# A change to a kernel

A Trainium2 kernel in raw Bass. Each change is traced through the code before it is run; then its result is given, and at the end why.

## The inputs

From the reference program:

~~~python
D_MODEL = 1024
BATCH = 1
SEQ = 256
DEPTH = 2
CHUNK = 64
N_MIXERS = 2
N_ATTN_LAYERS = (DEPTH + 1) // 2
N_REC_LAYERS = DEPTH // 2
N_HEADS = 16
HEAD_DIM = D_MODEL // N_HEADS
LEFT_CHUNKS = 8
BAND_CHUNKS = LEFT_CHUNKS + 1
BAND = BAND_CHUNKS * CHUNK
MAX_REL_DIST = 128
N_REL = 2 * MAX_REL_DIST + 1
NEG_INF = -1e30
D_RNN = D_MODEL
N_RG_BLOCKS = 8
RG_BLOCK = D_RNN // N_RG_BLOCKS
CONV_WIDTH = 4
RG_C = 8.0
D_FF = 4 * D_MODEL
RMS_EPS = 1e-6
N_A = DEPTH // 2
N_B = DEPTH - N_A
PLE_DIM = 256
RWKV_HEAD = 64
RWKV_HEADS = D_MODEL // RWKV_HEAD
DECAY_LORA = 64
ICLR_LORA = 64
GN_EPS = 64e-5
DIFF_HEAD = 64
DIFF_HEADS = D_MODEL // (2 * DIFF_HEAD)
ROPE_DIMS = DIFF_HEAD // 4
ROPE_THETA = 500000.0
Q_BLOCK = 128
NORM_EPS = 1e-6
SUBLN_EPS = 1e-5
_drawn_inputs = setup_inputs
def setup_inputs(seed=0):
    out = dict(first_inputs(seed))
    for name, value in second_inputs(seed + 1).items():
        if name != "x":
            out[name + "_2"] = value
    return out
def setup_inputs(seed=0):
    import zlib
    import numpy as np
    out = dict(_drawn_inputs(seed))
    spreads = {}
    factors = {'rec_b_ga': 8.0,
     'rec_b_gx': 8.0,
     'norm_post_2': 3.445,
     'a_lnx_g_2': 4.387,
     'a_lnx_b_2': 3.594,
     'kv_norm_2': 4.99,
     'b_subln_2': 6.981,
     'ple_norm_2': 3.707}
    for name, (base, spread) in spreads.items():
        noise = np.random.default_rng([zlib.crc32(name.encode()), seed]).standard_normal(out[name].shape)
        drawn = base * np.exp(spread * noise) if base else spread * noise
        out[name] = jnp.asarray(drawn.astype(out[name].dtype))
    for name, factor in factors.items():
        out[name] = (out[name] * factor).astype(out[name].dtype)
    return out
~~~

## The kernel

This version passes the check below. Parts that the changes do not touch are left out, as marked.

~~~python
from contextlib import ExitStack
import numpy as np
import concourse.bass as bass
from concourse import mybir
ALU = mybir.AluOpType
ACT = mybir.ActivationFunctionType
F32 = mybir.dt.float32
F32R = mybir.dt.float32r
AX = mybir.AxisListType
P = 128
SEQ, D = 256, 1024
NT, KT = SEQ // P, D // P
HALF = 512
HEADS, HD = 16, 64
EPS = 1e-6
PIECE = 1024
RING = 8
W_QKV, W_O, W_MLP0, W_REC, W_RO, W_MLP1 = 0, 6, 8, 24, 29, 31
W_RKVG, W_OUT_A, W_PLE0, W_KVQG, W_OUT_B, W_PLE1, W_TILES = 47, 55, 57, 60, 68, 70, 73
REC = ["x0", "x1", "x2", "x3", "x4", "x5", "g0", "x6", "x7", "g1", "y0", "y1", "g2", "g3", "y2", "y3", "y4", "y5", "y6", "y7"]
# ... lines 21 to 28 stand in the diff
    SPLITS.append(SPLITS[-1] + (_m not in PLAIN_PIECES))
COLS = ["norm_mix0", "norm_mix1", "norm_mlp0", "norm_mlp1", "b_in_x", "b_in_y", "conv_w0", "conv_w1", "conv_w2",
        "conv_w3", "conv_b", "b_ga", "b_gx", "a_param", "norm_pre0", "norm_pre1", "kv_norm",
        "mu0", "mu1", "mu2", "mu3", "mu4", "mu5"]
# ... lines 33 to 36 left out
for _name, _n in (("ident", 128), ("tri_incl", 128), ("mask_x", 256), ("mask_a", 192), ("causal", 384),
# ... lines 38 to 67 left out
def build(nc, x, w, cols, rows, consts, relt, lora1, lora2, pT, lam, out):
    with ExitStack() as ctx:
        def sb(name, shape):
            return ctx.enter_context(nc.sbuf_tensor(name, shape, F32))
        def sem(name):
            return ctx.enter_context(nc.semaphore(name))
# ... lines 74 to 84 left out
        psum = ctx.enter_context(nc.psum_tensor("psum", [P, 8, HALF], F32))
        def C(name):
            a, n = CONSTS[name]
            return con[:, a:a + n]
# ... lines 89 to 117 left out
        S = 2048
        high_r = place_r("high_r", 12 * S, RING * PIECE)
        piece_landed = [sem(f"piece_landed{i}") for i in range(RING)]
        high_made, low_made, piece_used = sem("high_made"), sem("low_made"), sem("piece_used")
        x_landed = sem("x_landed")
        par_landed, con_landed = sem("par_landed"), sem("con_landed")
        row_landed = [sem(f"row_landed{i}") for i in range(5)]
        act_step, dve_step, pool_step = sem("act_step"), sem("dve_step"), sem("pool_step")
        stat_sum, stat_var, stat_root, rstd_ready = sem("stat_sum"), sem("stat_var"), sem("stat_root"), sem("rstd_ready")
        h_ready = sem("h_ready")
        xg_high, xg_low = sem("xg_high"), sem("xg_low")
        first_low = sem("first_low")
        tp_filled = sem("tp_filled")
        tp_act, tp_dve = sem("tp_act"), sem("tp_dve")
        out_stored = sem("out_stored")
        N_STATS = 12
        STAT = {i: n + 1 for n, i in enumerate((0, 1, 3, 6, 8, 9))}
        ss, var, root, rstd = little(2 * N_STATS), little(2 * N_STATS), little(2 * N_STATS), little(2 * N_STATS)
# ... lines 136 to 152 left out
        def hold_clock(bank, n, square=None):
            sq = ident if square is None else square
            for _ in range(n):
                nc.tensor.matmul(psum[:, bank, 0:P], sq, sq, start=True, stop=True)
        def pe_transposes(pe, inst, src, ready=None, blocks=range(4)):
# ... lines 158 to 168 left out
        def pe_transposes_of_tile(pe, inst, src, t, ready=None):
# ... lines 170 to 189 left out
        def evacuate_pair(eng, inst, i, dst, b):
# ... lines 191 to 193 left out
            if i % 2 == 0:
                nc.scalar.copy(dd, filling(g)).then_inc(tp_act, 1)
# ... lines 196 to 199 left out
        def evacuate(eng, inst, b, dst, gain=None):
# ... lines 201 to 249 left out
        qkv_act, qkv_dve = sem("qkv_act"), sem("qkv_dve")
        sc_done, sc_read, mx_ready, exp_done, pt_filled, pt_copied, pv_done, o_ready = (
            sem(n) for n in ("sc_done", "sc_read", "mx_ready", "exp_done", "pt_filled", "pt_copied", "pv_done", "o_ready"))
        bias_ready = [sem(f"bias_ready{i}") for i in range(2)]
        z_relu, zz_ready, z_high, z_low = sem("z_relu"), sem("zz_ready"), sem("z_high"), sem("z_low")
        mask_set = sem("mask_set")
        ones_set = sem("ones_set")
        x_read, y_read, xc_ready, gates_read, og_high, og_low = (
            sem(n) for n in ("x_read", "y_read", "xc_ready", "gates_read", "og_high", "og_low"))
        scan_done, cb_ready = sem("scan_done"), sem("cb_ready")
        xn_ready, pad_zero, decay_ready, decay_part, m2_ready, m_ready, g_ready = (
            sem(n) for n in ("xn_ready", "pad_zero", "decay_ready", "decay_part", "m2_ready", "m_ready", "g_ready"))
        lor_landed, lam_landed = sem("lor_landed"), sem("lam_landed")
        mix_ready, lora_filled, lora_out, lora2_filled, lora2_read, sig_ready, cum_filled, cum_prev, decays, last_filled, last_read = (
            sem(n) for n in ("mix_ready", "lora_filled", "lora_out", "lora2_filled", "lora2_read", "sig_ready",
                             "cum_filled", "cum_prev", "decays", "last_filled", "last_read"))
        proj_act, proj_dve, kk_raw, kk_sq, kk_var, kk_root, kk_unit, k_ready, beta_kap, khat, bonus = (
            sem(n) for n in ("proj_act", "proj_dve", "kk_raw", "kk_sq", "kk_var", "kk_root", "kk_unit", "k_ready",
                             "beta_kap", "khat", "bonus"))
        hg_ready, h_tile0 = sem("hg_ready"), sem("h_tile0")
        part_sq, part_gain, h_half, gate_gain = sem("part_sq"), sem("part_gain"), sem("h_half"), sem("gate_gain")
        core_filled, core_dve, core_act, core_pool = ([sem(f"{n}{b}") for b in range(2)] for n in
                                                      ("core_filled", "core_dve", "core_act", "core_pool"))
        state_filled, state_ready, ys_filled, y_sq, y_var, y_root, y_ready, bv_ready, y_cent = (
            sem(n) for n in ("state_filled", "state_ready", "ys_filled", "y_sq", "y_var", "y_root", "y_ready",
                             "bv_ready", "y_cent"))
        r_ready = sem("r_ready")
        ys_taken = sem("ys_taken")
        gate_act, ge_ready = sem("gate_act"), sem("ge_ready")
        kv_act, kv_dve, roped, lam_sum, lam_exp, comb_ready, o_act, o_sq, o_var, o_root, od_ready, o_taken, rd_ready, b_scaled = (
            sem(n) for n in ("kv_act", "kv_dve", "roped", "lam_sum", "lam_exp", "comb_ready", "o_act", "o_sq", "o_var",
                             "o_root", "od_ready", "o_taken", "rd_ready", "b_scaled"))
        lam_done, w2_part = sem("lam_done"), sem("w2_part")
        a_ready = sem("a_ready")
        gate_pass, h_token, xb_high_made, xb_low_made = (sem(n) for n in ("gate_pass", "h_token", "xb_high_made", "xb_low_made"))
        tail_sq, tail_var, tail_root = sem("tail_sq"), sem("tail_var"), sem("tail_root")
        qn, kn, vn = (view(i * S, NT, D) for i in (0, 1, 2))
        qT, kT = view(3 * S, KT, SEQ), view(4 * S, KT, SEQ)
        ones = view(0, P)
        on = view(5 * S, NT, D)
        bias = view(6 * S, HEADS, 384)
# ... lines 291 to 293 left out
        XH, XL, XBH, XBL = (shaped(place_r(name, at * S, S), (KT, SEQ)) for name, at in
                            (("x_high", 10), ("x_low", 11), ("xb_high", 6), ("xb_low", 7)))
        xT2, xTb2 = (XH, XL), (XBH, XBL)
        table_spot = little(1)
        def junk_at(i):
            return view((5 if i < 6 else 8) * S, NT, D)
        nmx = little(2 * 2 * HEADS).rearrange("p (h t) -> p h t", t=2)
        sums = little(2 * 2 * HEADS).rearrange("p (h t) -> p h t", t=2)
        rsum = little(2 * 2 * HEADS).rearrange("p (h t) -> p h t", t=2)
# ... lines 303 to 310 stand in the diff
        zh, zl = (shaped(place_r(name, at * S, S), (2, 4, SEQ)) for name, at in (("zz_high", 1), ("zz_low", 2)))
        def used_piece(eng, m):
            eng.wait_ge(piece_used, m + 1)
        def used(eng, n):
            used_piece(eng, 4 * n + 3)
        def piece_ready(pe, m):
            if m in PLAIN_PIECES:
# ... lines 318 to 326 left out
        def pe_piece(pe, n, i, bank, lhs):
            m = 4 * n + i
            for t in range(NT):
# ... lines 330 to 336 stand in the diff
                    for q, (a, b) in enumerate(pairs):
                        ins = nc.tensor.matmul(psum[:, bank + t, :], a, b, start=(k == 0 and q == 0),
                                               stop=(k == KT - 1 and q == len(pairs) - 1))
            ins.then_inc(piece_used, 1)
        def pe_piece_of_tile(pe, n, i, bank, lhs, t):
            m = 4 * n + i
            tt = slice(t * P, (t + 1) * P)
            for j in range(2):
                k = 2 * i + j
                pairs = parts([x_[:, k, tt] for x_ in lhs], (high(m, 2, HALF)[:, j, :], low(m, 2, HALF)[:, j, :]))
                for q, (a, b) in enumerate(pairs):
                    ins = nc.tensor.matmul(psum[:, bank + t, :], a, b, start=(k == 0 and q == 0), stop=(k == KT - 1 and q == 2))
            return ins
        def pe_chunk(pe, n, c, lhs, banks_free, ready=None):
            for i in range(4):
# ... lines 352 to 356 left out
                pe_piece(pe, n, i, 2 * (c % 2), lhs)
# ... lines 358 to 384 left out
        xn5 = view(4 * S, NT, D)
# ... lines 386 to 388 left out
        WORK = 23040
        MN = view(10 * S, KT, 5, 64)
        M_OF, N_OF = {1: 3, 2: 0}, {0: 1, 1: 4, 2: 2}
        GR = 8
        U = [view(WORK + 4096 * b, GR, 5, HD) for b in range(2)]
        OFF = [view(WORK + 4096 * b + 2560, 2, GR, HD) for b in range(2)]
        WU = [view(WORK + 4096 * b + 2560, GR, P) for b in range(2)]
        XX = [view(WORK + 4096 * b + 3584, GR, HD) for b in range(2)]
        HF = KT // 2
        Sg = [[None] + [view(at + 256 * g, HF, 64) for g in range(3)] for at in (WORK + 8192, WORK)]
        stmp = [view(at + 768, HF, 64) for at in (WORK + 8192, WORK)]
        STATE_BANK, YS_BANKS = [3, 4], [(3, 7), (5, 6)]
        xg = view(9 * S, KT, SEQ)
# ... lines 402 to 406 left out
        ge = view(5 * S, NT, D)
        pss = [little(4).rearrange("p (c t) -> p c t", c=2) for _ in range(4)]
        posted = view(6 * S, NT, D)
# ... lines 410 to 412 left out
        mixture = {"k": xm[0], "w": view(4 * S, KT, SEQ), "a": view(5 * S, KT, SEQ), "v": xm[0], "r": xm[1], "g": xg}
        hg = view(7 * S, NT, D)
# ... lines 415 to 417 left out
        def part_added(m, t, c):
            return (h_ready, 2 * m + 2) if (t, c) == (1, 1) else (h_tile0, 3 * m + 2 * t + c + 1)
        DVE_AT = {s_: i for i, s_ in enumerate(["x0", "x1", 1, 2, 3, 4, 5, 6, 7, 8, 9, 10, 11])}
# ... lines 421 to 426 stand in the diff
        ORDER.append((11, 1))
        def slot(fi, hh, t):
            return 4 * hh + 2 * fi + t
        def core_wait(eng, sems, table, pp, b, step):
            eng.wait_ge(sems[b], pp * len(table) + table[step] + 1)
        kD, vD, qD, gD = (view(i * S, NT, D) for i in (0, 1, 2, 3))
        kDT, qDT, oD, oD2 = view(4 * S, KT, SEQ), view(5 * S, KT, SEQ), view(6 * S, NT, D), view(7 * S, NT, D)
# ... lines 434 to 436 left out
        lamb = view(9 * S + 1536, 4, 64)
        lamp = view(9 * S + 1792, 2, 64)
        lams, lame, nlam = little(2), little(2), little(1)
# ... lines 440 to 447 stand in the diff
        LAM0 = 0.8 - 0.6 * float(np.exp(-0.3))
        rd = [little(4).rearrange("p (c t) -> p c t", c=2) for _ in range(2)]
        def mlp_order():
# ... lines 451 to 459 left out
        def project_act(act, c):
            dst, half = QKV[c]
            used(act, W_QKV + c)
            nc.scalar.activation(dst[:, 0, half * HALF:(half + 1) * HALF], psum[:, QKV_BANK[c], :], ACT.Copy,
                                 scale=rstd[:, 0:1]).then_inc(qkv_act, 1)
        def project_dve(dve, c):
            dst, half = QKV[c]
            used(dve, W_QKV + c)
            nc.vector.tensor_scalar(dst[:, 1, half * HALF:(half + 1) * HALF], psum[:, QKV_BANK[c] + 1, :],
                                    rstd[:, 1:2], None, ALU.mult).then_inc(qkv_dve, 1)
        def attention_act(act, split_until):
            for hh in range(HEADS + 1):
# ... lines 472 to 484 left out
                if hh >= 1:
# ... lines 486 to 489 left out
                    nc.scalar.copy(sbuf_pt[:, g % 2, :], psum[:, 6 + g % 2, 0:384]).then_inc(pt_copied, 1)
# ... lines 491 to 504 left out
        def head_outputs(dve, settle, g):
# ... lines 506 to 508 left out
            dst = on[:, :, 4 * g * HD:(4 * g + 4) * HD].rearrange("p t (h d) -> p h t d", d=HD)
            src = psum[:, O_BANK[g], :].rearrange("p (h t d) -> p h t d", t=NT, d=HD)
# ... lines 511 to 599 left out
        def _(pool):
# ... lines 601 to 615 left out
            def load_row(r):
                pool.dma_start(row[:, r % 5, :], bass.AP(rows.tensor, r * D, [[0, P], [1, D]])).then_inc(row_landed[r % 5], 16)
# ... lines 618 to 653 left out
            nc.gpsimd.tensor_tensor(bonus_v.rearrange("p t (h d) -> p t h d", d=HD), vN.rearrange("p t (h d) -> p t h d", d=HD),
                                    bon.unsqueeze(3).broadcast_to([P, NT, HEADS, HD]), ALU.mult).then_inc(bv_ready, 1)
            for pp in range(GROUPS):
                for b in range(2):
# ... lines 658 to 663 stand in the diff
                    pool.wait_ge(row_landed[lb % 5], 16 * (lb // 5 + 1))
                    nc.gpsimd.tensor_tensor(bonus_v, bonus_v, row[:, lb % 5, :].unsqueeze(1).broadcast_to([P, NT, D]),
                                            ALU.add).then_inc(bv_ready, 1)
            for i in range(4):
                u = slice(2 * i, 2 * i + 2)
                pool.wait_ge(xg_high, i + 1)
                nc.gpsimd.tensor_tensor(XBL[:, u, :], xg[:, u, :], read(XBH[:, u, :]), ALU.subtract).then_inc(xg_low, 1)
            low_until(4 * W_PLE0)
            used(pool, W_RKVG + 7)
# ... lines 673 to 677 left out
            cosb = C("cos").rearrange("p (t f) -> p t f", t=NT).unsqueeze(2).broadcast_to([P, NT, 8, 8])
            sinb = C("sin").rearrange("p (t f) -> p t f", t=NT).unsqueeze(2).broadcast_to([P, NT, 8, 8])
# ... lines 680 to 719 left out
        def _(act):
            engines["act"] = act
            steps = [0]
            def settle(ins):
                steps[0] += 1
                ins.then_inc(act_step, 1)
                act.wait_ge(act_step, steps[0])
            def moments(i, src=h, tiles_ready=None):
# ... lines 728 to 733 left out
                nc.scalar.activation(root[:, 2 * i:2 * i + 2], var[:, 2 * i:2 * i + 2], ACT.Sqrt).then_inc(stat_root, 1)
            made = [0]
            LAST = 4 * W_TILES
            def split_until(until):
                for m in range(made[0], min(until, LAST)):
                    if m not in PLAIN_PIECES:
# ... lines 740 to 742 left out
                        nc.scalar.copy(high(m), raw(m)).then_inc(high_made, 1)
# ... lines 744 to 777 left out
            def tail_roots(i, n, t, done):
                act.wait_ge(tail_var, done)
                nc.scalar.activation(of_tile(root, i, n, t), of_tile(var, i, n, t), ACT.Sqrt).then_inc(tail_root, 1)
# ... lines 781 to 841 left out
            def og_high_part(i):
                act.wait_ge(o_ready, 5 + i)
                u = slice(2 * i, 2 * i + 2)
                nc.scalar.copy(XBH[:, u, :], og[:, u, :]).then_inc(og_high, 1)
# ... lines 846 to 872 left out
            def projected(c, dst):
                used(act, W_RKVG + c)
                nc.scalar.copy(dst[:, :, (c % 2) * HALF:(c % 2 + 1) * HALF], pair_out(c)).then_inc(proj_act, 1)
# ... lines 876 to 885 left out
            nc.scalar.copy(lt[0:64, 1, :], psum[0:64, 5, 0:SEQ]).then_inc(lora_out, 1)
# ... lines 887 to 903 left out
            nc.scalar.copy(pc.rearrange("p f g -> p (f g)"), psum[:, 4, 0:32]).then_inc(last_read, 1)
            act.wait_ge(bonus, 2)
            projected(4, vN)
            for n, (inst, slots) in enumerate(TF):
# ... lines 908 to 915 left out
            def y_deviation(half):
                act.wait_ge(y_var, half + 1)
                u = slice(8 * half, 8 * half + 8)
# ... lines 919 to 924 stand in the diff
                        y_square(0)
                        y_deviation(0)
                    f0, B = 4 * pp + 2 * b, 4 * b
                    core_wait(act, core_filled, PE_AT, pp, b, s_)
                    eight = lambda k: psum[:, B + k, :].rearrange("p (q n) -> p q n", q=GR)
                    if s_ == 2:
                        act.wait_ge(core_pool[b], pp + 1)
                        nc.scalar.copy(U[b][:, :, 1, :], eight(1))
                        ins = nc.scalar.copy(U[b][:, :, 3, :], eight(3))
                    elif s_ == 3:
                        nc.scalar.copy(U[b][:, :, 1, :], eight(1))
                        ins = nc.scalar.copy(XX[b], eight(2))
                    elif s_ == 4:
                        ins = nc.scalar.copy(XX[b], eight(2))
                    elif s_ in (6, 8):
                        ins = nc.scalar.copy(XX[b], eight(1))
                    elif s_ == 10:
                        ins = nc.scalar.activation(WU[b][:, 0:4, :], psum[:, B + 1, :].rearrange("p (q n) -> p q n", q=4),
# ... lines 943 to 949 left out
                    if pp == 1 and b == 1 and s_ in (2, 4, 6, 8):
                        u = slice(2 * (s_ // 2 - 1), 2 * (s_ // 2))
                        nc.scalar.copy(XBH[:, u, :], xg[:, u, :]).then_inc(xg_high, 1)
            core_wait(act, core_filled, PE_AT, GROUPS - 1, 0, 11)
            core_wait(act, core_filled, PE_AT, GROUPS - 1, 1, 11)
# ... lines 955 to 967 left out
            def post_root(i):
                act.wait_ge(stat_var, STAT[i])
                nc.scalar.activation(root[:, 2 * i:2 * i + 2], var[:, 2 * i:2 * i + 2], ACT.Sqrt).then_inc(stat_root, 1)
# ... lines 971 to 981 left out
            def embed(i, tile, e_n, T):
# ... lines 983 to 992 left out
                for t in range(NT):
# ... lines 994 to 997 left out
                    nc.scalar.activation(ge[:, t, HALF:D], psum[:, 6 + t, :], ACT.Sigmoid).then_inc(gate_act, 1)
# ... lines 999 to 1022 left out
            def kvqg_act(c):
                dst, j = KVQG[c]
# ... lines 1025 to 1038 left out
            def heads_square(g):
                act.wait_ge(pv_done, HEADS + 4 * g + 4)
                dst = oD2[:, :, g * HALF:(g + 1) * HALF].rearrange("p t (h d) -> p h t d", d=P)
                src = psum[:, 2:4, :].rearrange("p b (h t d) -> p (b h) t d", h=2, t=NT)
                nc.scalar.activation(dst, src, ACT.Square).then_inc(o_sq, 1)
# ... lines 1044 to 1047 left out
            for hh in range(HEADS + 2):
# ... lines 1049 to 1068 left out
                if hh < HEADS:
                    act.wait_ge(mx_ready, HEADS + hh + 1)
# ... lines 1071 to 1080 left out
                if hh >= 3 and hh % 2 == 1:
                    g = (hh - 3) // 2
                    act.wait_ge(pt_filled, HEADS + g + 1)
                    if g >= 2:
                        act.wait_ge(pv_done, HEADS + g - 1)
                    nc.scalar.copy(pt2[:, g % 2, :], psum[:, 6 + g % 2, 0:384]).then_inc(pt_copied, 1)
# ... lines 1087 to 1094 left out
        def _(dve):
            engines["dve"] = dve
            steps = [0]
            def settle(ins):
                steps[0] += 1
                ins.then_inc(dve_step, 1)
                dve.wait_ge(dve_step, steps[0])
            def rms(i, n=D, eps=EPS):
# ... lines 1103 to 1106 left out
                nc.vector.reciprocal(rstd[:, 2 * i:2 * i + 2], root[:, 2 * i:2 * i + 2]).then_inc(rstd_ready, 1)
# ... lines 1108 to 1180 left out
            for t in range(NT):
# ... lines 1182 to 1186 left out
                nc.vector.tensor_scalar(var[:, k], ss[:, k], 1.0 / D, EPS, ALU.mult, ALU.add).then_inc(tail_var, 1)
# ... lines 1188 to 1190 left out
                nc.vector.tensor_scalar(xn[:, t, :], h[:, t, :], rstd[:, k], None, ALU.mult).then_inc(xn_ready, 1)
# ... lines 1192 to 1257 left out
            r4 = rstd[:, 8:10]
            for t in range(NT):
                for c in range(2):
                    hl = slice(c * HALF, (c + 1) * HALF)
                    add_part(t, c)
                    dve.wait_ge(*part_added(1, t, c))
                    nc.vector.tensor_tensor(hg[:, t, hl], h[:, t, hl], nf[:, hl], ALU.mult).then_inc(hg_ready, 1)
                dve.wait_ge(tail_sq, 4 + 4 * t + 4)
# ... lines 1266 to 1280 stand in the diff
                if name == "v":
                    used(dve, W_RKVG + 1)
                if name == "g":
# ... lines 1284 to 1306 left out
            for i, (dst, name) in enumerate(((sg, "w0"), (aN, "a0"))):
                r_ = row_of(name)
                dve.wait_ge(lora2_filled, i + 1)
                nc.vector.tensor_tensor(dst, four_banks, r_.unsqueeze(1).broadcast_to([P, NT, D]), ALU.add).then_inc(lora2_read, 1)
# ... lines 1311 to 1357 left out
            def first_state(half):
                for b in range(2):
                    core_wait(dve, core_act, ACT_AT, half, b, 11)
                    core_wait(dve, core_dve, DVE_AT, half, b, 11)
# ... lines 1362 to 1364 left out
            def next_state(half, g):
                dve.wait_ge(state_filled, 2 * half + g)
                src = psum[:, STATE_BANK[half], 256 * (g - 1):256 * g].rearrange("p (f n) -> p f n", f=HF)
                settle(nc.vector.tensor_tensor(stmp[half], src, MN[:, half * HF:(half + 1) * HF, N_OF[g], :], ALU.add))
                nc.vector.tensor_tensor(Sg[half][g + 1], stmp[half], pcg(half, g), ALU.mult).then_inc(state_ready, 1)
            def take_outputs(half, par):
                dve.wait_ge(ys_filled, half + 1)
                for t, r_ in ((0, slice(64, P)), (1, slice(0, P))):
                    part = yN[r_, t, half * HALF:(half + 1) * HALF].rearrange("p (f c d) -> p f c d", c=2, d=HD)[:, :, par]
                    src = psum[r_, YS_BANKS[half][par], 256 * t:256 * t + 256].rearrange("p (f d) -> p f d", f=HF)
# ... lines 1375 to 1398 left out
            for pp in range(GROUPS):
                for s_, b in ORDER:
                    f0, B = 4 * pp + 2 * b, 4 * b
                    if pp == 1 and b == 1 and s_ == 1:
                        first_state(0)
                    if pp == 1 and b == 0:
# ... lines 1405 to 1411 left out
                    core_wait(dve, core_filled, PE_AT, pp, b, s_)
                    eight = lambda k: psum[:, B + k, :].rearrange("p (q n) -> p q n", q=GR)
                    Z = U[b][:, :, 0, :]
                    if isinstance(s_, str):
                        fi = int(s_[1])
                        mk = C("mask_x").unsqueeze(1).broadcast_to([P, NT, 4 * HD])
                        for hh in range(2):
                            q = slot(fi, hh, 0)
                            ins = nc.vector.tensor_tensor(U[b][:, q:q + 2, 1:5, :].rearrange("p t a n -> p t (a n)"),
# ... lines 1421 to 1430 stand in the diff
                        dve.wait_ge(core_pool[b], pp + 1)
                        ins = nc.vector.tensor_tensor(Z, eight(0), Z, ALU.add)
                    elif s_ == 4:
                        ins = nc.vector.tensor_tensor(Z, eight(3), Z, ALU.add)
# ... lines 1435 to 1440 left out
                    elif s_ == 10:
                        ins = nc.vector.tensor_scalar(WU[b][:, 4:8, :], psum[:, B + 2, :].rearrange("p (q n) -> p q n", q=4),
                                                      -1.0, None, ALU.mult)
                    else:
                        nc.vector.tensor_copy(MN[:, f0:f0 + 2, 3:5, :].rearrange("p f g i -> p f (g i)"),
                                              psum[:, B + 3, 0:256].rearrange("p (f n) -> p f n", f=2))
                        for c, src in enumerate((psum[:, B + 1, 0:256], psum[:, B + 3, 256:512])):
# ... lines 1448 to 1451 left out
                    ins.then_inc(core_dve[b], 1)
# ... lines 1453 to 1472 left out
            def add_normed(i, e):
# ... lines 1474 to 1476 left out
                nc.vector.tensor_scalar(var[:, rows2], ss[:, rows2], 1.0 / D, EPS, ALU.mult, ALU.add).then_inc(stat_var, 1)
                dve.wait_ge(stat_root, STAT[i])
                nc.vector.reciprocal(rstd[:, rows2], root[:, rows2]).then_inc(rstd_ready, 1)
# ... lines 1480 to 1498 left out
            def embed_dve(i, e_n, T, name):
# ... lines 1500 to 1507 left out
                for t in range(NT):
                    k = slice(2 * i + t, 2 * i + t + 1)
                    dve.wait_ge(gate_act, 3 * e_n + 2 + t)
                    nc.vector.tensor_tensor(ge[:, t, HALF:D], psum[:, 2 + t, :], ge[:, t, HALF:D], ALU.mult).then_inc(ge_ready, 1)
# ... lines 1512 to 1515 left out
                    nc.vector.tensor_scalar(var[:, k], ss[:, k], 1.0 / D, EPS, ALU.mult, ALU.add).then_inc(tail_var, 1)
# ... lines 1517 to 1542 left out
            def kvqg_dve(c):
                dst, j = KVQG[c]
# ... lines 1545 to 1557 left out
            def heads_norm(g):
# ... lines 1559 to 1561 left out
                dst = oD[:, :, hl].rearrange("p t (h d) -> p h t d", d=P)
                src = psum[:, 2:4, :].rearrange("p b (h t d) -> p (b h) t d", h=2, t=NT)
                per_head = rs_y[:, :, u].rearrange("p t h -> p h t").unsqueeze(3).broadcast_to([P, 4, NT, P])
                nc.vector.tensor_tensor(dst, src, per_head, ALU.mult).then_inc(o_taken, 1)
# ... lines 1566 to 1571 left out
            for hh in range(HEADS + 1):
                if hh < HEADS:
                    dve.wait_ge(sc_done, HEADS + hh + 1)
                    if hh >= 4:
                        dve.wait_ge(pt_filled, HEADS + hh // 2 - 1)
                    buf = sd[:, hh % 4, :]
                    nc.vector.scalar_tensor_tensor(out=buf, in0=psum[:, 4 + hh % 2, 0:384], scalar=HD ** -0.5,
                                                   in1=C("causal"), op0=ALU.mult, op1=ALU.add).then_inc(sc_read, 1)
                    dve.wait_ge(sc_read, HEADS + hh + 1)
                    nc.vector.tensor_reduce(nmx[:, hh, 1:2], buf[:, 0:256], AX.X, ALU.max, negate=True)
                    nc.vector.tensor_reduce(nmx[:, hh, 0:1], buf[:, 256:384], AX.X, ALU.max, negate=True).then_inc(mx_ready, 1)
                if hh >= 2 and hh % 2 == 0:
                    g = hh // 2 - 1
                    dve.wait_ge(exp_done, HEADS + 2 * g + 2)
                    if g >= 2:
                        dve.wait_ge(comb_ready, g - 1)
                    nc.vector.reciprocal(rd[g % 2], sums[:, 2 * g:2 * g + 2, :]).then_inc(rd_ready, 1)
# ... lines 1589 to 1608 left out
        def _(pe):
# ... lines 1610 to 1614 left out
            hold_clock(0, 14)
# ... lines 1616 to 1618 left out
            def qkv_piece(c, i):
                piece_ready(pe, 4 * (W_QKV + c) + i)
                pe_piece(pe, W_QKV + c, i, QKV_BANK[c], xT2)
            for c in range(2):
                for i in range(4):
                    if c == 0:
                        transposed(pe, T_H0)(i)
                    qkv_piece(c, i)
            qkv_out(1)
            for i in range(4):
                qkv_piece(2, i)
                if i == 0:
                    for b in range(2):
                        pe_transpose_pair(pe, T_Q, b, qn, b)
                if i == 1:
# ... lines 1634 to 1640 stand in the diff
                    if hh >= 2:
                        pe.wait_ge(sc_read, hh - 1)
                    p0, f = HD * (hh % 2), hh // 2
# ... lines 1644 to 1650 left out
                if hh < 8:
                    for n in range(FILLED[hh], FILLED[hh + 1]):
                        if n % 4 == 0:
                            qkv_out((2, 3, 5)[n // 4])
                        qkv_piece(3 + n // 4, n % 4)
# ... lines 1656 to 1682 left out
            for t in range(NT):
                if t == 1:
                    hold_clock(0, 6)
                pe.wait_ge(xn_ready, t + 1)
# ... lines 1687 to 1718 left out
            pe_chunk(pe, W_RO + 1, 1, xTb2, lambda pe, c: pe.wait_ge(y_read, 4), lambda i: pe.wait_ge(og_low, i + 1))
            pe_transposes(pe, T_H3, h, h_halves(pe, 3))
            mlp_pe(pe, 1, T_H3)
            for t in range(NT):
                if t == 1:
                    hold_clock(0, 16)
                pe.wait_ge(xn_ready, NT + t + 1)
# ... lines 1726 to 1824 left out
            for pp in range(GROUPS):
                for s_, b in ORDER:
                    f0, B = 4 * pp + 2 * b, 4 * b
                    dve_did = lambda st, p_=pp: core_wait(pe, core_dve, DVE_AT, p_, b, st)
                    act_did = lambda st, p_=pp: core_wait(pe, core_act, ACT_AT, p_, b, st)
# ... lines 1830 to 1846 left out
                    if isinstance(s_, str):
                        fi = int(s_[1])
                        f = f0 + fi
                        if fi == 0 and pp > 0:
                            dve_did(11, pp - 1)
                            act_did(11, pp - 1)
                        for t in range(NT):
                            for k, left in enumerate((bT, khT)):
                                for hh, c in CORNERS:
                                    hr = here[hh]
                                    ins = nc.tensor.matmul(psum[here[c], B + 2 * hh + fi, 256 * t + P * k:256 * t + P * k + P],
                                                           left[hr, f, tok(t, c)], KR[hr, f, :, tok(t, c)], start=True, stop=True)
                    elif s_ == 1:
                        dve_did("x0")
                        for fi in range(2):
                            for t in range(NT):
                                for hh, c in CORNERS:
                                    n = HD * (2 * fi + t)
                                    ins = nc.tensor.matmul(psum[here[c], B + 2 * hh, n:n + HD], KR[here[hh], f0 + fi, 0, tok(t, c)],
# ... lines 1866 to 1871 stand in the diff
                    elif s_ == 3:
                        dve_did(2)
                        act_did(2)
                        pe.wait_ge(core_pool[b], pp + 1)
# ... lines 1876 to 1883 left out
                    elif s_ == 5:
                        dve_did(4)
                        act_did(4)
# ... lines 1887 to 1892 stand in the diff
                        dve_did(s_ - 1)
                        act_did(s_ - 1)
                        ins = both(0, X_, U1)
                    elif s_ == 10:
                        dve_did(9)
                        for fi, hh, t, q in many:
                            for w_, rhs in enumerate((lambda c: kap[here[c], t, head(fi, hh)], lambda c: u[here[c], q, 3, :])):
                                for c in range(2):
                                    n = P * (q % 4) + HD * w_
                                    ins = nc.tensor.matmul(psum[here[c], B + 1 + q // 4, n:n + HD], z_(q, c), rhs(c),
                                                           start=True, stop=True)
                    else:
                        act_did(10)
                        dve_did(10)
                        if pp == 1:
                            pe.wait_ge(ys_taken, 2)
                        for fi in range(2):
                            f = f0 + fi
                            for t in range(NT):
# ... lines 1912 to 1925 left out
                                for hh, c in CORNERS:
                                    q = slot(fi, hh, t)
                                    n = (256 if c else 0) + P * fi + HD * t
                                    nc.tensor.matmul(psum[here[hh], B + 1 + 2 * c, n:n + HD], wu[here[c], q, 0:64], u[here[c], q, 2, :],
                                                     start=True, stop=True)
                                for hh in range(2):
                                    q = slot(fi, hh, t)
                                    for c in range(2):
                                        o = psum[here[c], B, 256 * t + HD * (2 * fi + hh):256 * t + HD * (2 * fi + hh) + HD]
                                        nc.tensor.matmul(o, u[here[c], q, 4, :], vN[here[c], t, head(fi, hh)], start=True, stop=False)
                                        ins = nc.tensor.matmul(o, u[here[c], q, 2, :], wu[here[c], q, 64:128], start=False, stop=True)
                    ins.then_inc(core_filled[b], 1)
                    if pp == 1 and b == 1 and s_ in (4, 5):
                        state_step(0, s_ - 3)
                    if pp == 1 and b == 1 and s_ == 6:
                        state_outputs(0)
            def core_done(b):
                core_wait(pe, core_dve, DVE_AT, GROUPS - 1, b, 11)
                core_wait(pe, core_act, ACT_AT, GROUPS - 1, b, 11)
            def gate_piece(j, i):
# ... lines 1946 to 1954 stand in the diff
            state_step(1, 1)
            gate_piece(0, 1)
            state_step(1, 2)
# ... lines 1958 to 1964 left out
            def embed_pe(tile, e_n, T):
                pe.wait_ge(lor_landed, 48 + 16 * e_n)
                hold_clock(4, 3)
# ... lines 1968 to 2013 left out
            hold_clock(0, 14)
            pe_transposes_of_tile(pe, T_H7, h, 1, token_ready(1))
            def kvqg_out(n):
                pe.wait_ge(kv_act, n)
                pe.wait_ge(kv_dve, min(n, 6))
            def kvqg_piece(c, i):
                piece_ready(pe, 4 * (W_KVQG + c) + i)
                pe_piece(pe, W_KVQG + c, i, KVQG_BANK[c], KVQG_X[c])
            for c in range(2):
                for i in range(4):
# ... lines 2024 to 2027 left out
                    kvqg_piece(c, i)
            kvqg_out(1)
            for i in range(4):
                kvqg_piece(2, i)
                if i == 1:
# ... lines 2033 to 2041 stand in the diff
                    if hh >= 2:
                        pe.wait_ge(sc_read, HEADS + hh - 1)
                    p0, f = HD * (hh % 2), hh // 2
                    q, k = qDT[p0:p0 + HD, f, :], kDT[p0:p0 + HD, f, :]
                    nc.tensor.matmul(psum[:, 4 + hh % 2, 0:256], q[:, P:2 * P], k, start=True, stop=True)
                    nc.tensor.matmul(psum[:, 4 + hh % 2, 256:384], q[:, 0:P], k[:, 0:P], start=True, stop=True).then_inc(sc_done, 1)
                if hh in PAIR_AT2:
                    i, which, b = PAIR_AT2[hh]
                    kvqg_out(4 + which)
                    pe.wait_ge(roped, 3 + which)
                    pe_transpose_pair(pe, T_QB, i, (kD, qD)[which], b)
                if hh < HEADS:
                    for n in range(FILLED2[hh], FILLED2[hh + 1]):
                        if n % 4 == 0:
                            kvqg_out((2, 3, 5, 6, 7)[n // 4])
                        kvqg_piece(3 + n // 4, n % 4)
                if hh == 5:
                    kvqg_out(4)
# ... lines 2060 to 2064 left out
                if hh in PV_AT2:
                    g = PV_AT2[hh]
                    pe.wait_ge(pt_copied, HEADS + g + 1)
# ... lines 2068 to 2073 left out
                if 3 <= hh < HEADS + 3 and hh % 2 == 1:
                    g = (hh - 3) // 2
                    if hh == HEADS + 1:
                        pe.wait_ge(sc_read, 2 * HEADS)
                        pe.wait_ge(od_ready, 1)
                        pe_transposes(pe, T_OB, oD, blocks=(0, 1))
                    if g >= 2:
                        pe.wait_ge(pt_copied, HEADS + g - 1)
# ... lines 2082 to 2130 left out
    both = np.stack([gates, gates], 1).transpose(4, 0, 1, 2, 3, 5).reshape(P, 4096)
# ... lines 2132 to 2186 left out
~~~

## The check

Each version is built for the chip and then run in the instruction-level simulator with its race detector on. The run must end, and the outputs must be finite and agree with the reference within bounds. A version can fail by a data race, a semaphore race, a deadlock, NaN or inf, wrong values, a read of memory that it has not written, or a refusal by the build. The simulator fills memory that was never written with NaN and refuses most reads of bytes that still belong to an earlier tile.

## Change 1, to the kernel above

~~~diff
--- before.py
+++ after.py
@@ -21,8 +21,7 @@
 REC_AT = {name: 4 * W_REC + i for i, name in enumerate(REC)}
 PLAIN = {W_RO, W_PLE0, W_PLE1} | set(range(W_RKVG, W_RKVG + 7))
 UNUSED_PIECES = {4 * n + i for n in (W_PLE0, W_PLE1) for i in (2, 3)}
-GATE_SPLIT = {4 * (W_RKVG + 6) + i for i in (1, 2, 3)}
-PLAIN_PIECES = {REC_AT[f"g{i}"] for i in range(4)} | {4 * n + i for n in PLAIN for i in range(4)} - GATE_SPLIT
+PLAIN_PIECES = {REC_AT[f"g{i}"] for i in range(4)} | {4 * n + i for n in PLAIN for i in range(4)}
 MLP_TILES = set(range(W_MLP0, W_MLP0 + 16)) | set(range(W_MLP1, W_MLP1 + 16))
 SPLITS = [0]
 for _m in range(4 * W_TILES):
@@ -303,8 +302,8 @@
         QKV = [(qn, 0), (kn, 0), (vn, 0), (qn, 1), (kn, 1), (vn, 1)]
         QKV_BANK = [0, 2, 0, 2, 0, 0]
         O_BANK = [2, 3, 0, 1]
-        FILL = [2, 1, 1, 2, 2, 2, 1, 1]
-        FILLED = [sum(FILL[:hh]) for hh in range(len(FILL) + 1)]
+        FILL = [1, 1, 1, 2, 2, 2, 1, 1]
+        FILLED = [1 + sum(FILL[:hh]) for hh in range(len(FILL) + 1)]
         TILE_AT = {2: 3, 4: 4, 7: 5}
         PAIR_AT = {4: (0, 0, 2), 5: (1, 0, 3), 6: (2, 1, 2), 7: (3, 1, 3)}
         zr, zz = view(0, 4, SEQ), view(1024, 4, SEQ)
@@ -330,7 +329,7 @@
                 tt = slice(t * P, (t + 1) * P)
                 for j in range(2):
                     k = 2 * i + j
-                    if m in PLAIN_PIECES:
+                    if n in PLAIN:
                         pairs = ((lhs[:, k, tt], raw(m, 2, HALF)[:, j, :]),)
                     else:
                         pairs = parts([x_[:, k, tt] for x_ in lhs], (high(m, 2, HALF)[:, j, :], low(m, 2, HALF)[:, j, :]))
@@ -421,6 +420,8 @@
         ACT_AT = {s_: i for i, s_ in enumerate([2, 3, 4, 6, 8, 10, 11])}
         PE_AT = {s_: i for i, s_ in enumerate(["x0", "x1"] + list(range(1, 12)))}
         GROUPS = 2
+        off_raw, off_made = ([sem(f"{n}{b}") for b in range(2)] for n in ("off_raw", "off_made"))
+        raw_blocks = lambda B: psum[:, B:B + 4:2, 0:256].rearrange("p h (q n) -> p h q n", q=4)
         ORDER = [("x0", 0), ("x1", 0), (1, 0), ("x0", 1), ("x1", 1)]
         for _s in range(2, 12):
             ORDER += [(_s, 0), (_s - 1, 1)]
@@ -440,8 +441,8 @@
         KVQG = [(kD, 0), (qD, 0), (vD, 0), (kD, 1), (qD, 1), (vD, 1), (gD, 0), (gD, 1)]
         KVQG_BANK = [0, 2, 0, 2, 0, 0, 0, 0]
         KVQG_X = [xTb2, xT2, xTb2, xTb2, xT2, xTb2, xT2, xT2]
-        FILL2 = [2, 1, 1, 2, 2, 2, 1, 1, 1, 1, 1, 1, 1, 1, 1, 1]
-        FILLED2 = [sum(FILL2[:hh]) for hh in range(HEADS + 1)]
+        FILL2 = [0, 1, 1, 2, 2, 2, 1, 1, 1, 1, 1, 1, 1, 1, 1, 1]
+        FILLED2 = [2 + sum(FILL2[:hh]) for hh in range(HEADS + 1)]
         TILE_AT2 = {2: 3, 4: 4, 7: 5, 11: 6, 15: 7}
         PAIR_AT2 = {5: (0, 0, 2), 6: (1, 0, 3), 7: (2, 1, 2), 8: (3, 1, 3)}
         PV_AT2 = {2 * g + 5 + (g >= 4): g for g in range(8)}
@@ -658,6 +659,11 @@
                     core_wait(pool, core_dve, DVE_AT, pp, b, "x1")
                     nc.gpsimd.tensor_tensor(U[b][:, :, 0, :], U[b][:, :, 1, :], C("eye2").unsqueeze(1).broadcast_to([P, GR, HD]),
                                             ALU.add).then_inc(core_pool[b], 1)
+                    pool.wait_ge(off_raw[b], pp + 1)
+                    for m in range(2):
+                        mk = C("mask_a")[:, (m + 1) * HD:(m + 2) * HD].unsqueeze(1).broadcast_to([P, GR, HD])
+                        ins = nc.gpsimd.tensor_tensor(OFF[b][:, m], OFF[b][:, 1], mk, ALU.mult)
+                    ins.then_inc(off_made[b], 1)
                 if pp == 0:
                     lb = ROWS.index("lnx_b")
                     pool.wait_ge(bv_ready, 1)
@@ -919,6 +925,9 @@
                 nc.scalar.activation(rt_y[:, :, u], vr_y[:, :, u], ACT.Sqrt).then_inc(y_root, 1)
             for pp in range(GROUPS):
                 for s_, b in ORDER:
+                    if s_ == 1:
+                        core_wait(act, core_dve, DVE_AT, pp, b, 1)
+                        nc.scalar.copy(OFF[b][:, 1].rearrange("p (h q) n -> p h q n", h=2), raw_blocks(4 * b)).then_inc(off_raw[b], 1)
                     if s_ not in ACT_AT:
                         continue
                     if pp == 1 and s_ == 11 and b == 0:
@@ -1266,15 +1275,14 @@
                 tail_sum(1, 4, t)
                 tail_sum(2, 5, t)
                 k4, k5 = slice(8 + t, 9 + t), slice(10 + t, 11 + t)
+                nc.vector.tensor_scalar(var[:, k5], ss[:, k5], 1.0 / D, None, ALU.mult)
                 settle(nc.vector.tensor_scalar(var[:, k4], ss[:, k4], 1.0 / D, EPS, ALU.mult, ALU.add))
-                settle(nc.vector.reciprocal(var[:, k5], var[:, k4]))
-                settle(nc.vector.tensor_tensor(var[:, k5], var[:, k5], ss[:, k5], ALU.mult))
-                nc.vector.tensor_scalar(var[:, k5], var[:, k5], 1.0 / D, EPS, ALU.mult, ALU.add).then_inc(tail_var, 1)
+                nc.vector.scalar_tensor_tensor(out=var[:, k5], in0=var[:, k4], scalar=EPS, in1=var[:, k5], op0=ALU.mult,
+                                               op1=ALU.add).then_inc(tail_var, 1)
                 dve.wait_ge(tail_root, NT + t + 1)
                 settle(nc.vector.reciprocal(of_tile(rstd, 4, 2, t), of_tile(root, 4, 2, t)))
-                settle(nc.vector.tensor_tensor(ss[:, k4], rstd[:, k4], rstd[:, k5], ALU.mult))
                 dve.wait_ge(hg_ready, 2 * t + 2)
-                nc.vector.tensor_scalar(xn5[:, t, :], hg[:, t, :], ss[:, k4], None, ALU.mult).then_inc(xn_ready, 1)
+                nc.vector.tensor_scalar(xn5[:, t, :], hg[:, t, :], rstd[:, k5], None, ALU.mult).then_inc(xn_ready, 1)
             settle(nc.vector.memset(xTs[:, :, 0:1], 0.0))
             def mix(i):
                 name = MIXES[i]
@@ -1421,10 +1429,8 @@
                                                           psum[:, B + 2 * hh + fi, :].rearrange("p (t n) -> p t n", t=NT),
                                                           mk, ALU.mult)
                     elif s_ == 1:
-                        src = psum[:, B:B + 4:2, 0:256].rearrange("p h (q n) -> p h q n", q=4)
-                        for m, dst in enumerate((XX[b], OFF[b][:, 0], OFF[b][:, 1])):
-                            mk = C("mask_a")[:, m * HD:(m + 1) * HD].unsqueeze(1).unsqueeze(1).broadcast_to([P, 2, 4, HD])
-                            ins = nc.vector.tensor_tensor(dst.rearrange("p (h q) n -> p h q n", h=2), src, mk, ALU.mult)
+                        mk = C("mask_a")[:, 0:HD].unsqueeze(1).unsqueeze(1).broadcast_to([P, 2, 4, HD])
+                        ins = nc.vector.tensor_tensor(XX[b].rearrange("p (h q) n -> p h q n", h=2), raw_blocks(B), mk, ALU.mult)
                     elif s_ == 2:
                         ins = nc.vector.tensor_copy(XX[b], eight(2))
                     elif s_ == 3:
@@ -1634,7 +1640,7 @@
                     qkv_out(2)
                     for b in range(2):
                         pe_transpose_pair(pe, T_Q, 2 + b, kn, b)
-            hold_clock(4, 3)
+            qkv_piece(3, 0)
             bank_out(pe, 4 * T_Q + 3)
             for hh in range(HEADS + 3):
                 if hh < HEADS:
@@ -1866,6 +1872,7 @@
                                                            bT[here[hh], f0 + fi, tok(t, c)], start=True, stop=True)
                     elif s_ == 2:
                         dve_did(1)
+                        pe.wait_ge(off_raw[b], pp + 1)
                         both(1, X_, U1)
                         both(2, U1, X_)
                         ins = both(3, lambda fi, hh, t, q, c: u[here[c], q, 3, :], V_)
@@ -1887,6 +1894,7 @@
                         ins = both(0, X_, Z_)
                     elif s_ in (6, 8):
                         dve_did(s_ - 1)
+                        pe.wait_ge(off_made[b], pp + 1)
                         both(1, Z_, lambda fi, hh, t, q, c: C("eye2")[here[c], :])
                         ins = both(2, lambda fi, hh, t, q, c: o_[here[c], (s_ - 6) // 2, q, :], Z_)
                     elif s_ in (7, 9):
@@ -1946,9 +1954,9 @@
                 if j == 0:
                     mixed("g")(i)
                 piece_ready(pe, 4 * (W_RKVG + 6 + j) + i)
-                if (j, i) != (0, 0):
+                if j == 1:
                     pe.wait_ge(xg_low, i + 1)
-                pe_piece(pe, W_RKVG + 6 + j, i, 2 * j, xTb2 if (j, i) != (0, 0) else xg)
+                pe_piece(pe, W_RKVG + 6 + j, i, 2 * j, xTb2 if j == 1 else xg)
             core_done(0)
             gate_piece(0, 0)
             core_done(1)
@@ -2033,9 +2041,12 @@
                     pe.wait_ge(roped, 1)
                     for b in range(2):
                         pe_transpose_pair(pe, T_KB, b, kD, b)
+            kvqg_out(2)
+            kvqg_piece(3, 0)
             pe.wait_ge(roped, 2)
             for b in range(2):
                 pe_transpose_pair(pe, T_KB, 2 + b, qD, b)
+            kvqg_piece(3, 1)
             bank_out(pe, 4 * T_KB + 3)
             for hh in range(HEADS + 5):
                 if hh < HEADS:
~~~

### Trace

1. The diff, in order.
 - `GATE_SPLIT` goes, so all four pieces of tile 53 (`W_RKVG + 6`) become plain.
 - `FILL`/`FILLED` and `FILL2`/`FILLED2` shift their start.
 - `pe_piece` tests `n in PLAIN`.
 - New semaphores `off_raw[b]` and `off_made[b]`, and a lambda `raw_blocks`.
 - Pool multiplies `OFF[b]` by masks. ACT copies PSUM banks B and B+2 into `OFF[b][:, 1]`.
 - DVE regroups the norm of slots 4 and 5.
 - DVE step 1 writes only `XX[b]`.
 - `qkv_piece(3, 0)` replaces `hold_clock(4, 3)`.
 - PE step 2 waits `off_raw`; steps 6 and 8 wait `off_made`.
 - `gate_piece` uses `xg` for all of j = 0.
 - `kvqg_piece(3, 0)` and `(3, 1)` move before the loop, with `kvqg_out(2)`.

2. Plain pieces. `PLAIN` holds W_RO = 29, 57, 70 and 47..53. Does `n in PLAIN` disagree with `m in PLAIN_PIECES` for any piece given to `pe_piece`? After the change they differ only on the REC `g` pieces (m = 102, 105, 108, 109; n = 25 to 27). The printed `pe_piece` callers pass W_QKV, W_KVQG, W_RO or W_RKVG tiles, not REC tiles. For n = 53, `raw(m, 2, HALF)` is paired with `lhs[:, k, tt]`, and `lhs` is now `xg`, a single F32 view, for i = 0..3. Tile 54 is outside PLAIN and gets `xTb2`, a pair. `SPLITS` derives from `PLAIN_PIECES`, so counts built on it move together. The operands match their form.

3. `xg` readiness and lifetime. Pieces (0, 1..3) lost `xg_low`. Does anything still order the read of `xg` after its write? `if j == 0: mixed("g")(i)` runs for each i, as it already had to for (0,0), the one piece that read `xg` directly. For j = 1 `pe.wait_ge(xg_low, i + 1)` now also covers i = 0. `lamb` at 9S+1536 reuses `xg` bytes; Pool has `used(pool, W_RKVG + 7)`, meaning `piece_used` >= 220, behind every gate matmul, and whoever loads `lamb` is in unprinted lines. The printed waits order it.

4. Fill counts. Old FILLED: 0,2,3,4,6,8,10,11,12. New: 1,2,3,4,6,8,10,11,12. At hh = 0 the loop issues only n = 1; n = 0 is the early piece. The skipped guard was `qkv_out(2)`; it now stands under `i == 1`, ahead of the early piece on the same queue. Chunk 3 uses bank 2, last held by chunk 1, so two evacuated chunks suffice. n = 4 and n = 8 keep `qkv_out(3)` and `qkv_out(5)`. FILLED2 old 0,2,3; new 2,2,3: two early pieces, then n = 2 at hh = 1. `kvqg_out(2)` precedes them explicitly.

5. Can the early pieces collide with transposes? The waits for T_H0 are interleaved with chunk 0 in banks 0 and 1, and then chunk 1 runs in banks 2 and 3, while `bank_out(pe, 4 * T_Q + 3)` waits for the T_Q transposes to be copied out before the scores in banks 4 and 5. That points to the upper banks for transposes, though their bank formula is left out. Can they stall? Piece 12 of the group needs ring slot m-8, piece 4, already consumed. ACT must have split piece 12 before it blocks on a later PE transpose or score; the `split_until` calls there are left out, so the printed lines show no cycle. A residual risk remains.

6. Norm algebra. Old: rstd4·rstd5 with v5 = m5/v4 + EPS, which gives 1/sqrt(m5 + EPS·v4). New: `var[:, k5]` = ss5/D, then v4·EPS + var5; the scale is `rstd[:, k5]`. Identical. The first unsettled write to `var[:, k5]` precedes the settled write to `var[:, k4]` on the same FIFO engine; the settle then waits before the combined read. The Trainium skill says the Vector queue is strict FIFO, so the later completion covers the earlier one.
 `ss[:, k5]` is now read right after `tail_sum(2, 5, t)`, where before two settles stood between. Is it settled? The body of `tail_sum` is left out, so this point stays open. `rstd[:, k5]` is read after a settle of the reciprocal.

7. OFF path, first trip, pp = 0, b = 0. PE step 1 fills banks 0 and 2 (0:256). DVE waits `core_filled`, writes XX, and increments `core_dve[0]` to 3. ACT waits `core_dve[0]` >= 0·13+2+1 = 3, copies, and sets `off_raw[0]` to 1. The two PSUM readers are thus serialized, which the Trainium skill requires for one bank and quadrant. PE step 2 writes banks 1, 2, 3; does bank 2 overwrite what ACT reads? `pe.wait_ge(off_raw[b], pp + 1)` stands before `both(2, ...)`. Between the two steps PE works on b = 1, banks 4 to 7.

8. Pool part. m = 0: OFF0 = OFF1·mask[64:128]; m = 1: OFF1 = OFF1·mask[128:192] in place. Does the second write harm the first read? Both are elementwise on the same partitions, and each Q7 core finishes its share of one instruction before the next, as the Trainium skill states; a cross-core read does not occur, though the page does not say how the detector judges the pair. `ins.then_inc(off_made[b], 1)` is on the last. Operands are all F32 SBUF, [P, 8, 64]. PE step 6 waits `off_made` >= pp+1; step 8 repeats it.

9. Aliasing. OFF and WU[b] both cover WORK+4096b+2560, 1024 floats. WU is written at step 10 after `core_filled` of step 10, hence after PE's step 8 reads. At pp = 1 ACT overwrites WU bytes after `core_dve[0]` >= 16, which DVE signals only after PE's pp = 1 step 1, behind PE step 11 of pp = 0. Pool follows ACT. XX at +3584 is disjoint.

10. Cycles among the new waits. ACT order: (1,0), (2,0), (1,1), (3,0). ACT at (2,0) needs `core_pool[0]`, which Pool raises before waiting `off_raw[0]`. Pool then handles b = 1: x1 of b = 1 needs only PE and DVE, whose order puts it before (2,0). At (2,1) PE needs `off_raw[1]`, raised at ACT (1,1). Last trip, pp = 1, b = 1: DVE's `first_state(0)` waits for ACT step 11 of pp = 0, already issued before ACT's pp = 1 loop. Each chain moves forward. ACT's `continue` comes after the new copy, because 1 is not in `ACT_AT`.

11. Weighing. No printed line yields a fault. The riskiest new access is ACT's read of banks B and B+2 into bytes shared with WU, closed by `core_wait(act, core_dve, DVE_AT, pp, b, 1)` and by PE's `off_raw` wait. The unseen split schedule and `tail_sum` body leave some room for a hang or race. The forecast is a pass.

Verdict before the run: it passes the check (chance of passing: 77 in 100).

### Result

The version passed the check. It also gave the right result on a Trainium2 chip.

## Why change 1 passed

A near version failed with a data race:

~~~text
PsumBankConflict: PSUM bank conflict (core 0): Activation READ(psum) and the earlier DVE READ(psum) both use PSUM bank 0, partitions 0-31, and nothing orders them: the earlier instruction is DVE instruction #387 and engine Activation is only synchronized with DVE instructions through #384.
Prior Instruction I-3846 : DVE TensorTensor wait:S[core_filled0]>=3 out=[dt.float32@arena_set+26624:[[32800, 128], [1, 512]]] in=[dt.float32@psum_set:[[4096, 128], [1024, 2], [1, 256]], dt.float32@con_set+512:[[1186, 128], [0, 2], [0, 4], [1, 64]]] op=AluOpType.mult  update:S[core_dve0]++1
[cut]
~~~

From that version to this one:

~~~diff
--- before.py
+++ after.py
@@ -927,5 +927,5 @@
                 for s_, b in ORDER:
                     if s_ == 1:
-                        core_wait(act, core_filled, PE_AT, pp, b, 1)
+                        core_wait(act, core_dve, DVE_AT, pp, b, 1)
                         nc.scalar.copy(OFF[b][:, 1].rearrange("p (h q) n -> p h q n", h=2), raw_blocks(4 * b)).then_inc(off_raw[b], 1)
                     if s_ not in ACT_AT:
~~~

Group step 1 is the weak point. PE fills banks B and B+2, and two engines then read those same banks through `raw_blocks`: DVE's masked multiply into `XX[b]` and ACT's copy into `OFF[b][:, 1]`.

Here ACT runs `core_wait(act, core_dve, DVE_AT, pp, b, 1)`. For `pp = 0`, `b = 0` that means `core_dve[0]` >= 3, the value DVE reaches only when its own step 1 read completes. The other side is closed by PE's `pe.wait_ge(off_raw[b], pp + 1)`, which stands before step 2 rewrites bank B+2.

The near version had `core_wait(act, core_filled, PE_AT, pp, b, 1)`, so `core_filled[0]` >= 3. The message shows the DVE instruction waiting on that same value: `wait:S[core_filled0]>=3`. One PE increment released both readers. ACT was ordered with DVE only through #384, while the read was #387, so bank 0, partitions 0-31, had two unordered reads.

The rule comes from the message and from the PSUM page of the Trainium skill: two engines on one bank and quadrant collide even when both read. The near version on a chip: not run.

The trace in hindsight. The forecast was right. Step 7 decided it: it found the two PSUM readers and the `core_dve[0]` >= 3 wait that the near version lacked.

Step 3 is false at "now also covers i = 0": the old test `(j, i) != (0, 0)` was already true for (1, 0). Step 4 is false at "it now stands under `i == 1`": that `qkv_out(2)` is an unchanged line.

Step 5 guessed the transpose banks and rested on left-out `split_until` calls; step 6 left the body of `tail_sum` open. The pass settles, for the simulator, that no hang or race arose there; the chip run gave the right result.

To carry over. When a change gives a second engine a read of a PSUM bank that another engine already reads, check that its wait is on the first reader's completion; a wait on the producer alone releases both readers together.
